# A change to a kernel

A Trainium2 kernel in raw Bass. Each change is traced through the code before it is run; then its result is given, and at the end why.

## The inputs

From the reference program:

~~~python
D_MODEL = 2048
BATCH = 1
SEQ = 256
DEPTH = 1
HEAD_DIM = 64
ATTN_WIDTH = D_MODEL // 2
N_Q_HEADS = ATTN_WIDTH // HEAD_DIM
N_KV_HEADS = N_Q_HEADS // 4
GQA_GROUP = N_Q_HEADS // N_KV_HEADS
N_BRANCH = 3
CMP_LEN = 32
CMP_STRIDE = 16
CMP_OVERLAP = CMP_LEN // CMP_STRIDE
SLC_LEN = 64
SLC_TOPK = 16
WINDOW = 512
Q_BLOCK = 64
CONV_CHANNELS = D_MODEL - ATTN_WIDTH
CONV_TAPS = 31
D_MIX = ATTN_WIDTH + CONV_CHANNELS
D_FF = ((8 * D_MODEL // 3 + 255) // 256) * 256
FFN_CONV_TAPS = 3
N_BUCKETS = 32
MAX_DISTANCE = 128
NORM_EPS = 1e-6
NEG_INF = -1e30
Q_COLS = ATTN_WIDTH
KV_COLS = N_BRANCH * 2 * N_KV_HEADS * HEAD_DIM
GATE_COLS = N_BRANCH * N_Q_HEADS
CONV_IN_COLS = 2 * CONV_CHANNELS
IN_COLS = Q_COLS + KV_COLS + GATE_COLS + CONV_IN_COLS
MLA_HEADS = 8
MLA_Q_RANK = 512
MLA_KV_RANK = 256
MLA_NOPE_DIM = 128
MLA_ROPE_DIM = 64
MLA_QK_DIM = MLA_NOPE_DIM + MLA_ROPE_DIM
MLA_V_DIM = 128
MLA_WIDTH = MLA_HEADS * MLA_V_DIM
ROPE_THETA = 10000.0
Q_BLOCK_2 = 128
def setup_inputs(seed=0):
    out = dict(first_inputs(seed))
    for name, value in second_inputs(seed + 1).items():
        if name != "x":
            out[name + "_2"] = value
    return out
def setup_inputs(seed=0):
    import zlib
    import numpy as np
    out = dict(_drawn_inputs(seed))
    spreads = {}
    factors = {'mix_norm_g': 4.098,
     'conv_b': 4.257,
     'conv_ln_g': 4.16,
     'conv_ln_b': 8.0,
     'ffn_norm_g': 3.388,
     'ffn_conv_b': 6.464,
     'b_ada_2': 2.714,
     'g_pre_mix_2': 3.229,
     'g_post_mix_2': 5.002,
     'g_q_2': 8.0,
     'g_kv_2': 8.0,
     'g_gla_2': 18.528,
     'g_pre_ffn_2': 4.539,
     'g_post_ffn_2': 21.602}
    for name, (base, spread) in spreads.items():
        noise = np.random.default_rng([zlib.crc32(name.encode()), seed]).standard_normal(out[name].shape)
        drawn = base * np.exp(spread * noise) if base else spread * noise
        out[name] = __import__('jax').numpy.asarray(drawn.astype(out[name].dtype))
    for name, factor in factors.items():
        out[name] = (out[name] * factor).astype(out[name].dtype)
    return out
~~~

## The kernel

This version passes the check below. Parts that the changes do not touch are left out, as marked.

~~~python
import concourse.bass as bass
from concourse import mybir
from contextlib import ExitStack
import numpy as np
F32 = mybir.dt.float32
F32R = mybir.dt.float32r
I32 = mybir.dt.int32
ALU = mybir.AluOpType
ACT = mybir.ActivationFunctionType
AX = mybir.AxisListType
P = 128
T = 256
TT = T // P
D = 2048
KD = D // P
HALF = 1024
HEADS, KV_HEADS, GQA, DH = 16, 4, 4, 64
CMP_LEN, CMP_STRIDE = 32, 16
NCMP = T // CMP_STRIDE - CMP_LEN // CMP_STRIDE + 1
N_BRANCH = 3
BUCKETS, MAX_DISTANCE = 32, 128
CONV_TAPS, CONV_CH = 31, 1024
CONV_TILES = CONV_CH // P
DFF = 5632
FF_TILES = DFF // P
FF_HALF = FF_TILES // 2
EPS = 1e-6
MASKED = -1e30
MLA_HEADS, Q_RANK, KV_RANK, NOPE, ROPE = 8, 512, 256, 128, 64
ROPE2 = ROPE // 2
MLA_SCALE = float(np.float32((NOPE + ROPE) ** -0.5))
GLA_HEADS, GLA_K, GLA_V, GLA_CHUNK, GATE_RANK = 4, 128, 256, 64, 16
# ... lines 33 to 41 left out
    for pair in range(KV_HEADS // 2):
# ... lines 43 to 47 left out
def query_place(h):
    hk, g = divmod(h, GQA)
    return (hk // 2) * GQA + g, DH * (hk % 2)
MIX_ORDER = [*range(KD // 2, KD), *range(KD // 2)]
class Plan:
# ... lines 53 to 68 left out
    def put_ada(self):
        v, half, kt = self.ada.pop(0)
# ... lines 71 to 89 left out
    def project(self, key, mat, col, n, k0=0, nk=KD, order=None):
        self.groups[key] = [self.piece(mat, kt, col, n) for kt in order or range(k0, k0 + nk)]
# ... lines 92 to 102 left out
def make_plan():
    p = Plan()
    kv = HEADS * DH
    for s in range(2):
        for j in range(2):
            p.project(("cmp", s, j), "w_in", kv + 256 * s + P * j, P)
    p.raw("cmp_w1", "cmp_w1", 2 * CMP_LEN * DH // CHUNK)
    for br in (1, 2):
        for j in range(2):
            p.project(("key", br, j), "w_in", kv + 512 * br + P * j, P)
    for j in range(8):
        p.project(("query", j), "w_in", P * j, P)
    p.project("value", "w_in_v", 0, 512)
    gates = kv + N_BRANCH * 512
    p.project("gates", "w_in", gates, N_BRANCH * HEADS)
    conv = gates + N_BRANCH * HEADS
    p.pool_rate = 0.34
    for j in range(CONV_TILES):
# ... lines 121 to 127 stand in the diff
            p.project(("up_a", j), "w_up", P * j, P)
            p.project(("up_g", j), "w_up", DFF + P * j, P)
        for n in range(4):
            p.project(("down1", half, n), "w_down", 512 * n, 512, FF_HALF * half, FF_HALF)
    p.finish_ada()
    p.pool_rate = 0.0
    p.project("c_q", "w_in_2", 0, Q_RANK)
    p.project("c_kv", "w_in_2_kv", 0, KV_RANK + ROPE + GATE_RANK)
    at = Q_RANK + KV_RANK + ROPE
    for h in range(GLA_HEADS):
        p.project(("gla_q", h), "w_in_2", at + P * h, P)
    at += GLA_HEADS * GLA_K
    for h in range(GLA_HEADS):
        p.project(("gla_k", h), "w_in_2", at + P * h, P)
    at += GLA_HEADS * GLA_K
    for n in range(2):
        p.project(("gla_v", n), "w_in_2", at + 512 * n, 512)
# ... lines 145 to 161 left out
    for half in range(2):
# ... lines 163 to 165 left out
        for n in range(4):
            p.project(("down2", half, n), "w_ffn_down", 512 * n, 512, FF_HALF * half, FF_HALF)
# ... lines 168 to 170 left out
def fields(sizes):
    at, out = 0, {}
    for name, n in sizes:
        out[name] = (at, at + n)
        at += n
    out["_width"] = at
    return out
LASTING = fields([
    ("identity", P), ("ones", P), ("causal", 2 * P), ("mix_norm_g", KD), ("ffn_norm_g", KD),
    ("final_norm_g", KD), ("g_pre_mix", KD), ("g_post_mix", KD), ("g_pre_ffn", KD),
    ("g_post_ffn", KD), ("b_ada", 6 * KD), ("c", KD), ("ffn_conv_w", 3 * 2 * FF_TILES),
# ... lines 182 to 192 stand in the diff
PHASE2 = fields([
    ("w_gate_up", GLA_HEADS * GLA_K), ("chunk_restart", T), ("inv_freq", ROPE2),
    ("chunk_causal", P),
])
class Line:
    def __init__(self, sem, name):
        self.sem, self.name, self.count, self.seen, self.steps = sem, name, 0, {}, []
    def wait(self, *tokens):
        for t in tokens:
# ... lines 202 to 206 left out
            name, sem, value = t
            if self.seen.get(name, 0) < value:
                self.seen[name] = value
                self.steps.append(lambda e, s=sem, v=value: e.wait_ge(s, v))
    def do(self, step, *after, signal=True):
        self.wait(*after)
        if not signal:
            self.steps.append(step)
            return None
        self.count += 1
        self.steps.append(lambda e: step(e).then_inc(self.sem, 1))
        return self.name, self.sem, self.count
    def play(self, engine):
        for step in self.steps:
            step(engine)
def two_blocks(nc, WEIGHTS, X, PARAMS, PARAMS1, PARAMS2, POSITIONS, OUT):
    plan = make_plan()
    widths = chunk_widths(plan)
    starts = [P * s for s in np.concatenate([[0], np.cumsum(widths)]).tolist()]
    ctx = ExitStack()
    with ctx:
        base = -(-nc.sbuf_base // 64) * 64
        at = {}
        cursor = base
        LAST_BYTES = -(-LASTING["_width"] * 4 // 64) * 64
        PHASE_BYTES = -(-max(PHASE1["_width"], PHASE2["_width"]) * 4 // 64) * 64
        for name, size in (
            ("raw", RAW_SLOTS * CHUNK * 4), ("hi", PART_SLOTS * CHUNK * 4), ("lo", PART_SLOTS * CHUNK * 4),
            ("h", 2 * KD * T * 4), ("mid", 2 * FF_HALF * T * 4), ("x", TT * D * 4), ("wide", TT * D * 4),
            ("acc", 2 * HALF * 4), ("last", LAST_BYTES), ("phase", PHASE_BYTES), ("stat", 2048),
        ):
# ... lines 238 to 244 stand in the diff
        w_hi = place("w_hi", "hi", 0, [P, PART_SLOTS, CHUNK], F32R)
        w_lo = place("w_lo", "lo", 0, [P, PART_SLOTS, CHUNK], F32R)
        h_hi = place("h_hi", "h", 0, [P, KD, T], F32R)
        h_lo = place("h_lo", "h", KD * T * 4, [P, KD, T], F32R)
        mix_hi = place("mix_hi", "mid", 0, [P, KD, T], F32R)
        mix_lo = place("mix_lo", "mid", KD * T * 4, [P, KD, T], F32R)
        ff_hi = place("ff_hi", "mid", 0, [P, FF_HALF, T], F32R)
        ff_lo = place("ff_lo", "mid", FF_HALF * T * 4, [P, FF_HALF, T], F32R)
        mid_tail = 2 * KD * T * 4
# ... lines 254 to 256 left out
        lasting = place("lasting", "last", 0, [P, LASTING["_width"]])
# ... lines 258 to 261 left out
        identity, ones, causal = param("identity"), param("ones"), param("causal")
# ... lines 263 to 268 left out
        banks = [ctx.enter_context(nc.psum_tensor(f"bank{b}", [P, 512], F32)) for b in range(8)]
        bank_read = [None] * 8
# ... lines 271 to 273 left out
        PE = Line(sem("pe_done"), "pe")
        DVE = Line(sem("dve_done"), "dve")
        ACTE = Line(sem("act_done"), "act")
        POOL = Line(sem("pool_done"), "pool")
        SP = Line(sem("sp_done"), "sp")
        raw_sems = [sem(f"raw_landed{i}") for i in range(RAW_SLOTS)]
        def load(name, dst, src, *after, line=None):
            s = sem(name)
            (line or SP).wait(*after)
            (line or SP).steps.append(lambda e: e.dma_start(dst, src).then_inc(s, 16))
# ... lines 284 to 294 left out
        def load_chunks():
            while state["loaded"] < len(widths):
# ... lines 297 to 303 left out
                SP.steps.append(lambda e, d=dst, s=src, k=i % RAW_SLOTS: e.dma_start(d, s).then_inc(raw_sems[k], 16))
                state["loaded"] += 1
        def split(dst_hi, dst_lo, src, *after, rest=DVE):
            hi = ACTE.do(lambda e: e.activation(dst_hi, src, ACT.Copy), *after)
            return rest.do(lambda e: e.tensor_tensor(dst_lo, src, dst_hi.bitcast(F32), ALU.subtract), hi)
# ... lines 309 to 325 left out
        def ada_step(i, src):
            _, kt, col, _ = plan.chunks[i][0]
            v, half = col // D, (col % D) // HALF
# ... lines 329 to 341 left out
        def ada_reduce(v, half, slot, acc_done):
# ... lines 343 to 349 left out
            lo, hi = LASTING["b_ada"][0] + v * KD + half * n, LASTING["b_ada"][0] + v * KD + (half + 1) * n
# ... lines 351 to 366 left out
        def projection(key, n, out_of, outs, act_hi, act_lo, after, tile):
            got = plan.groups[key]
            base_k = min(kt for _, _, kt in got)
            last = None
            for at_piece, (i, off, kt) in enumerate(got):
                prepare(i)
                k = kt - base_k
                hi, lo = parts(i, off, n)
                ends = pieces_left[i] == 1
                first_k, last_k = at_piece == 0, at_piece == len(got) - 1
                need = after(k) if callable(after) else after
                for o, out in enumerate(outs):
                    if tile:
                        a_hi, a_lo = act_hi[:, k, :], act_lo[:, k, :]
                        trio = ((hi, a_hi), (hi, a_lo), (lo, a_hi))
                    else:
                        a_hi, a_lo = act_hi[:, k, o * P:(o + 1) * P], act_lo[:, k, o * P:(o + 1) * P]
                        trio = ((a_hi, hi), (a_hi, lo), (a_lo, hi))
                    for q, (s, m) in enumerate(trio):
                        final = o == len(outs) - 1 and q == 2
                        last = PE.do(lambda e, s=s, m=m, out=out, st=first_k and q == 0, en=last_k and q == 2:
                                     e.matmul(out, s, m, start=st, stop=en),
                                     part_of[i][1], need, [bank_read[b] for b in out_of] if first_k else None,
                                     signal=final and (ends or last_k))
                if ends:
                    piece_used(i, last)
                    prepare(i + AHEAD)
                    if not last_k:
                        yield
                else:
                    pieces_left[i] -= 1
# ... lines 398 to 408 stand in the diff
            outs = [banks[b][:, 0:n] for b in pair]
            return outs, pair, (yield from projection(key, n, list(pair), outs, act_hi, act_lo, after, False))
        def finish(steps):
            while True:
                try:
# ... lines 414 to 421 stand in the diff
            def __init__(self, *stages):
                self.stages = list(stages)
            def step(self, n=1):
                while n > 0 and self.stages:
                    try:
                        next(self.stages[0])
                        n -= 1
                    except StopIteration:
                        self.stages.pop(0)
            def finish(self):
                while self.stages:
                    self.step()
        def odd_bank():
            b = ODD_BANKS[turn["odd"] % 2]
            turn["odd"] += 1
            return b
# ... lines 438 to 448 left out
        class RowSquares:
# ... lines 450 to 452 left out
            def add(self, tt, n, src, after):
# ... lines 454 to 463 left out
        def transpose_split(src, nk, gain, shift, dst_hi, dst_lo, work, work_free, after, dst_free=None):
            done = []
            for k in range(nk):
# ... lines 467 to 470 left out
                g, hi, lo = gain(k), dst_hi(k), dst_lo(k)
# ... lines 472 to 487 left out
        def norm_to_h(rs, rs_done, after, gain, shift, work, work_free, wide_free, extra=None):
# ... lines 489 to 500 left out
        phase1 = place("phase1", "phase", 0, [P, PHASE1["_width"]])
        params1_landed = load("params1_landed", phase1[:, :], PARAMS1)
        load_chunks()
        def param1(name):
            a, b = PHASE1[name]
            return phase1[:, a:b]
        work1 = place("work1", "free", 0, [P, 2, T])
        work1_free = [None, None]
        silu_c = stats(KD)
        silu_c_done = ACTE.do(lambda e: e.activation(silu_c, param("c"), ACT.Silu), params_landed)
        g1 = param("mix_norm_g")
        rs, rs_done = rms_factors(lambda tt: x[:, tt, :], D, lambda tt: wide[:, tt, :], lambda tt: x_landed[tt])
        h_ready = norm_to_h(rs, rs_done, x_landed, lambda k: g1[:, k:k + 1], None, work1, work1_free, rs_done, params_landed)
# ... lines 514 to 525 stand in the diff
        POOL.steps.append(lambda e: e.dma_start(rows_dram.rearrange("h (p w) -> h p w", p=P),
                                              table[:, :].unsqueeze(1).to_broadcast([HEADS, P, ROW])).then_inc(rows_written, 16))
        along = rows_dram[:, P - 1:P - 1 + P * (ROW - 1)].rearrange("h (p w) -> p h w", w=ROW - 1)[:, :, 0:T]
        bias_landed = ("bias_landed", sem("bias_landed"), 16)
# ... lines 530 to 544 stand in the diff
        for s in range(2):
            for j in range(2):
                out, b, t = tile(("cmp", s, j), h_hi, h_lo, h_of)
                for half in range(2):
                    add = pos[:, s, half * CMP_STRIDE:(half + 1) * CMP_STRIDE].unsqueeze(1).to_broadcast([P, T // CMP_STRIDE, CMP_STRIDE])
                    u = DVE.do(lambda e, s=s, j=j, half=half, out=out, add=add: e.tensor_tensor(
                        tokens[:, s, half, j, :].rearrange("p (n l) -> p n l", l=CMP_STRIDE),
# ... lines 552 to 559 stand in the diff
        per = CHUNK // DH
        for s in range(2):
            b = odd_bank()
            for l in range(CMP_LEN):
                i = chunks_w1[(s * CMP_LEN + l) // per]
                for base_p in (0, DH):
                    rows = slice(base_p, base_p + DH)
                    w1_ap = raw[rows, i % RAW_SLOTS, (l % per) * DH:(l % per + 1) * DH]
                    half, within = divmod(l, CMP_STRIDE)
                    first = half * CMP_STRIDE + within
                    moving = tokens[rows, s, half, :, first:first + CMP_STRIDE * (NCMP - 1) + 1:CMP_STRIDE]
                    t = PE.do(lambda e, b=b, rows=rows, w1_ap=w1_ap, moving=moving, l=l: e.matmul(
                        banks[b][rows, 0:2 * NCMP].rearrange("p (j n) -> p j n", j=2), w1_ap, moving, start=l == 0, stop=l == CMP_LEN - 1),
                        arrived(i), tokens_done[2 * s + 1], bank_read[b],
                        signal=base_p == DH and l % per == per - 1)
                if l % per == per - 1:
                    released[i] = t
            prepare(chunks_w1[2 * s + 1])
            load_chunks()
            t = ACTE.do(lambda e, s=s, b=b: e.activation(hidden[:, s, :], banks[b][:, 0:2 * NCMP], ACT.Silu), t)
            bank_read[b] = t
            b2 = odd_bank()
            if s == 0:
                for base_p in (0, DH):
# ... lines 584 to 590 stand in the diff
                    base_p = DH * (hk % 2)
                    rows = slice(base_p, base_p + DH)
                    j = hk // 2
                    u = PE.do(lambda e, b=b2, rows=rows, hk=hk, j=j: e.matmul(banks[b][0:NCMP, hk * DH:(hk + 1) * DH], hidden[rows, 1, j * NCMP:(j + 1) * NCMP],
                                                                             w2[rows, 1, :], start=True, stop=True), t, u, bank_read[b2])
                vcmp_done = bank_read[b2] = DVE.do(lambda e, b=b2: e.tensor_copy(vcmp[:, :, :].rearrange("p h d -> p (h d)"), banks[b][0:NCMP, 0:KV_HEADS * DH]), u)
        w1_used = t
        keys = place("keys", "mid", mid_tail + 8192, [P, 2, 2, T])
        queries = place("queries", "mid", mid_tail, [P, 8, T])
        values = place("values", FR, 10240, [P, TT, 2, KV_HEADS * DH])
        gates = place("gates", FR, 14336, [P, TT, HEADS, N_BRANCH])
        for br in range(2):
            for j in range(2):
                out, b, t = tile(("key", br + 1, j), h_hi, h_lo, h_of)
                keys_done = bank_read[b] = ACTE.do(lambda e, br=br, j=j, out=out: e.activation(keys[:, br, j, :], out, ACT.Copy), t)
        for j in range(8):
            out, b, t = tile(("query", j), h_hi, h_lo, h_of)
            queries_done = bank_read[b] = ACTE.do(lambda e, j=j, out=out: e.activation(queries[:, j, :], out, ACT.Copy, scale=DH ** -0.5), t)
        outs, pair, t = group("value", 512, h_hi, h_lo, h_of)
# ... lines 610 to 636 stand in the diff
        t = DVE.do(lambda e: e.tensor_tensor(cmp_p[:, :, :], cmp_p[:, :, :], cmp_max.unsqueeze(2).to_broadcast([P, NU, NCMP]), ALU.subtract), t)
        t = ACTE.do(lambda e: e.activation(flat, flat, ACT.Exp), t)
        t = DVE.do(lambda e: e.tensor_reduce(cmp_sum, cmp_p[:, :, :], AX.X, ALU.add), t)
        t = DVE.do(lambda e: e.reciprocal(cmp_coef, cmp_sum), t)
        t = DVE.do(lambda e: e.tensor_tensor(cmp_coef.rearrange("p (t h) -> p t h", t=TT), cmp_coef.rearrange("p (t h) -> p t h", t=TT),
                                             gates[:, :, :, 0], ALU.mult), t, gates_done)
# ... lines 643 to 655 stand in the diff
        mix_ready = [None] * KD
        def unit_scores(u):
            h, tt = units[u]
            n = P * (tt + 1)
            j, base_p = query_place(h)
            rows = slice(base_p, base_p + DH)
            hk = h // GQA
            b = u % 2
            for br in range(2):
                t = PE.do(lambda e, br=br: e.matmul(banks[b][:, br * n:(br + 1) * n], queries[rows, j, tt * P:(tt + 1) * P],
                                                    keys[rows, br, hk // 2, 0:n], start=True, stop=True),
                          queries_done, keys_done, bank_read[b], signal=br == 1)
            s = scores[u % 3][:, :, 0:n]
            add = bias[:, h, T - n:T].unsqueeze(1).to_broadcast([P, 2, n])
            t = DVE.do(lambda e: e.tensor_tensor(s, banks[b][:, 0:2 * n].rearrange("p (b c) -> p b c", b=2), add, ALU.add),
                       t, unit_free["scores"][u % 3], bias_done[-1])
# ... lines 672 to 702 left out
        def unit_output(u, ct, wt):
# ... lines 704 to 706 left out
            base_p = DH * (h % 2)
            rows = slice(base_p, base_p + DH)
# ... lines 709 to 711 left out
            for br in range(2):
                for sb in range(nb):
                    end = br == 1 and sb == nb - 1
                    t = PE.do(lambda e, br=br, sb=sb, end=end: e.matmul(out, values[:, sb, br, hk * DH:(hk + 1) * DH],
                                                                        weights_T[:, br * nb + sb, :], start=False, stop=end),
                              wt, values_done, signal=end)
            unit_free["T"] = unit_free["cmp_T"] = t
            cols = slice(tt * P, (tt + 1) * P)
            t = split(mix_hi[rows, h // 2, cols], mix_lo[rows, h // 2, cols], out, t)
            bank_read[b] = mix_ready[h // 2] = t
        pad_done = [DVE.do(lambda e, s=s: e.memset(conv_u[:, s, 0:PAD], 0.0), w1_used) for s in range(4)]
        conv_w = param1("conv_w").rearrange("p (j t) -> p j t", j=CONV_TILES)
        conv_b = param1("conv_b")
        y_done = [None] * CONV_TILES
        u_ready = [None] * CONV_TILES
        ln_mean = place("ln_mean", FR, 16640, [P, T])
        ln_rs = place("ln_rs", FR, 16640 + 1024, [P, T])
        ln_q = place("ln_q", FR, 8960, [P, T])
        ln_sq = place("ln_sq", "mid", (KD // 2) * T * 4, [P, CONV_TILES, T])
# ... lines 731 to 744 stand in the diff
                    yield
                last = {}
                for tap in (PAD, *range(PAD)):
                    for j in (j0, j0 + 1):
                        u, y, w = conv_u[:, j % 4, tap:tap + T], conv_y[:, j, :], conv_w[:, j, tap:tap + 1]
                        if tap == PAD:
                            last[j] = DVE.do(lambda e, u=u, y=y, w=w, j=j: e.tensor_scalar(y, u, w, conv_b[:, j:j + 1], ALU.mult, ALU.add), u_ready[j])
                        else:
                            last[j] = DVE.do(lambda e, u=u, y=y, w=w: e.scalar_tensor_tensor(y, u, w, y, ALU.mult, ALU.add), last[j])
                        yield
                y_done[j0], y_done[j0 + 1] = last[j0], last[j0 + 1]
        def conv_norm():
            for j in range(CONV_TILES):
                t = PE.do(lambda e, j=j: e.matmul(banks[6][:, 0:T], ones, conv_y[:, j, :], start=j == 0, stop=j == CONV_TILES - 1),
                          y_done[j], bank_read[6], signal=j == CONV_TILES - 1)
            t = ACTE.do(lambda e: e.activation(ln_mean[:, :], banks[6][:, 0:T], ACT.Copy, scale=1.0 / CONV_CH), t, cmp_p_done)
# ... lines 761 to 815 left out
        def residual_groups(name, act_hi, act_lo, after, add_to, squares=None):
            done = [None, None]
            for n in range(4):
                outs, pair, t = group((*name, n), 512, act_hi, act_lo, after)
# ... lines 820 to 826 left out
        def fresh_groups(name, act_hi, act_lo, after, dst_of, dst_free, squares=None):
            done = [None, None]
            for n in range(4):
                outs, pair, t = group((*name, n), 512, act_hi, act_lo, after)
# ... lines 831 to 837 left out
        junk = place("junk", FR, 10240, [P, 512])
        squares = RowSquares(junk[:, :], [attention_done, conv_done])
        x_done = residual_groups(("out1",), mix_hi, mix_lo, lambda k: mix_ready[k], x, squares)
        work2 = place("work2", FR, 0, [P, 2, T])
# ... lines 842 to 844 left out
        ff_w = param("ffn_conv_w").rearrange("p (j t) -> p j t", t=3)
        ff_b = param("ffn_conv_b")
        ffn_a = place("ffn_a", FR, 2048, [P, 2, T])
        ffn_g = place("ffn_g", FR, 4096, [P, 2, T])
        ff_free = [conv_done, conv_done]
        def conv3(out, b, t, y, j, free):
            t = ACTE.do(lambda e: e.activation(y, out, ACT.Identity, scale=ff_w[:, j, 2:3], bias=ff_b[:, j:j + 1]), t, free)
            t = DVE.do(lambda e: e.scalar_tensor_tensor(y[:, 1:T], out[:, 0:T - 1], ff_w[:, j, 1:2], y[:, 1:T], ALU.mult, ALU.add), t)
# ... lines 853 to 872 stand in the diff
        run_deferred(True)
        phase2 = place("phase2", "phase", 0, [P, PHASE2["_width"]])
        params2_landed = load("params2_landed", phase2[:, :], PARAMS2, conv_done)
        positions = place("positions", "phase", -(-PHASE2["_width"] * 4 // 64) * 64, [P, TT], I32)
        positions_landed = load("positions_landed", positions[:, :], POSITIONS, conv_done)
        def param2(name):
            a, b = PHASE2[name]
            return phase2[:, a:b]
        def broadcast_row(vec, diag, diag_free, vec_done):
            done = []
            for q in range(4):
                for k in range(4):
                    t = DVE.do(lambda e, q=q, k=k: e.tensor_scalar(diag[:, q % 2, k * P:(k + 1) * P], identity, vec(4 * q + k), None, ALU.mult),
                               diag_free[q % 2], vec_done)
                diag_free[q % 2] = t = PE.do(lambda e, q=q: e.matmul(banks[q][:, :], ones, diag[:, q % 2, :], start=True, stop=True), t, bank_read[q])
                done.append(t)
# ... lines 889 to 920 left out
        outs, pair, t = group("c_q", Q_RANK, h_hi, h_lo, h_of)
        c_q_done, c_kv_done = [None] * TT, [None] * TT
        for tt in range(TT):
            c_q_done[tt] = bank_read[pair[tt]] = ACTE.do(lambda e, tt=tt, out=outs[tt]: e.activation(c_q[:, tt, :], out, ACT.Copy), t, acc_free)
        outs, pair, t = group("c_kv", KV_RANK + ROPE + GATE_RANK, h_hi, h_lo, h_of)
        for tt in range(TT):
# ... lines 927 to 936 left out
        for tt in range(TT):
# ... lines 938 to 942 left out
        for bits in (7, 8, 8, 24):
            m, ex = np.frexp(rest)
            part = float(np.ldexp(np.round(m * 2 ** bits), int(ex) - bits))
# ... lines 946 to 978 left out
        for tt in range(TT):
# ... lines 980 to 983 left out
        def rope(src1, src2, dst1, dst2, heads, tt, after, temps):
            cos_b = cosine[:, tt, :].unsqueeze(1).to_broadcast([P, heads, ROPE2])
            sin_b = sine[:, tt, :].unsqueeze(1).to_broadcast([P, heads, ROPE2])
            ta, tb = temps
# ... lines 988 to 997 left out
        for tt in range(TT):
# ... lines 999 to 1011 left out
        C = GLA_CHUNK
        decayed = [None] * GLA_HEADS
        decay_work_free = [down_done, down_done]
        def decays():
            for h in range(GLA_HEADS):
# ... lines 1017 to 1022 left out
                bg = b_gate[:, h:h + 1]
# ... lines 1024 to 1054 left out
        for name, dst, func in (("gla_v", gla_v, ACT.Copy), ("gla_r", gla_o, ACT.Silu)):
            for n in range(2):
                steps = group_steps((name, n), 512, h_hi, h_lo, h_of)
                while True:
                    try:
                        next(steps)
                    except StopIteration as end:
                        outs, pair, t = end.value
# ... lines 1063 to 1080 left out
        def gla():
            for h in range(GLA_HEADS):
# ... lines 1083 to 1092 left out
                for tt in range(TT):
                    a_done = DVE.do(lambda e, tt=tt, at_=at_: e.copy_predicated(at_[:, tt, :], keep, banks[7][:, tt * P:(tt + 1) * P]), t, before, at_zero)
# ... lines 1095 to 1097 left out
                for n in range(N_CHUNKS - 1):
                    b = 6 + n % 2
                    rows = slice(C * (n % 2), C * (n % 2) + C)
# ... lines 1101 to 1110 left out
                for tt in range(TT):
# ... lines 1112 to 1115 left out
                    for n in (2 * tt, 2 * tt + 1):
                        if n == 0:
                            continue
                        rows = slice(C * (n % 2), C * (n % 2) + C)
# ... lines 1120 to 1147 left out
        outs, pair, t = group("q_rope", MLA_HEADS * ROPE, cq_hi, cq_lo, lambda k: cq_ready[k])
        linear.step(1)
        for tt in range(TT):
# ... lines 1151 to 1172 left out
        for n in range(2):
            outs, pair, t = group(("mla_v", n), 512, ckv_hi, ckv_lo, lambda k: ckv_ready[k])
# ... lines 1175 to 1186 left out
        def latent_scores(u):
# ... lines 1188 to 1190 left out
            rows = slice(ROPE * (h % 2), ROPE * (h % 2) + ROPE)
# ... lines 1192 to 1240 left out
        def gated_residual(gate_v, squares, folded_token, diag_free):
# ... lines 1242 to 1244 left out
            after = RowSquares(junk[:, :], squares.last[1])
# ... lines 1246 to 1263 left out
        for half in range(2):
            ff_done = []
            for j in range(FF_HALF * half, FF_HALF * (half + 1)):
                s = j % 2
                out_g, bg, t = tile(("gate", j), h_hi, h_lo, h_of)
# ... lines 1269 to 1271 left out
                jj = j - FF_HALF * half
                t = sw_free[s] = split(ff_hi[:, jj, :], ff_lo[:, jj, :], sw_g[:, s, :], t)
                ff_done.append(t)
            after = lambda k, d=ff_done: d[k]
# ... lines 1276 to 1285 left out
        for tt in range(TT):
            SP.wait(x_done[tt])
            SP.steps.append(lambda e, tt=tt: e.dma_start(OUT[tt * P:(tt + 1) * P, :], x[:, tt, :]).then_inc(stored, 16))
        SP.wait(("stored", stored, 16 * TT))
        assert state["prepared"] == state["loaded"] == len(widths), state
        assert not any(pieces_left[i] for i in range(len(widths)) if plan.kinds[i] == "split")
# ... lines 1292 to 1307 left out
def bucket_of(distance):
    n = np.maximum(distance, 0)
    exact = BUCKETS // 2
    nf = np.maximum(n, 1).astype(np.float32)
    large = exact + (np.log(nf / np.float32(exact)) / np.float32(np.log(MAX_DISTANCE / exact)) * (BUCKETS - exact)).astype(np.int32)
    return np.where(n < exact, n, np.minimum(large, BUCKETS - 1))
# ... lines 1314 to 1321 left out
def layout(i):
# ... lines 1323 to 1350 left out
    p, c = np.arange(P)[:, None], np.arange(2 * P)[None, :]
    conv_w = lambda w: w.T.reshape(-1, P, w.shape[0]).transpose(1, 0, 2).reshape(P, -1)
    lasting = pack(LASTING, {
        "identity": np.eye(P), "ones": np.ones((P, P)),
        "causal": np.where(P + p - c >= 0, 0.0, MASKED),
        "mix_norm_g": by_partition(i["mix_norm_g"][0]), "ffn_norm_g": by_partition(i["ffn_norm_g"][0]),
        "final_norm_g": by_partition(i["final_norm_g"]), "g_pre_mix": by_partition(i["g_pre_mix_2"][0]),
        "g_post_mix": by_partition(i["g_post_mix_2"][0]), "g_pre_ffn": by_partition(i["g_pre_ffn_2"][0]),
        "g_post_ffn": by_partition(i["g_post_ffn_2"][0]), "b_ada": by_partition(i["b_ada_2"][0]),
        "c": by_partition(i["c_2"][0]), "ffn_conv_w": conv_w(i["ffn_conv_w"][0]),
        "ffn_conv_b": by_partition(i["ffn_conv_b"][0]), "g_q": by_partition(i["g_q_2"][0]),
# ... lines 1362 to 1375 stand in the diff
        "conv_ln_g": by_partition(i["conv_ln_g"][0]), "conv_ln_b": by_partition(i["conv_ln_b"][0]),
        "any_block": (np.arange(T) >= CMP_LEN - 1).astype(np.float32).reshape(TT, P).T,
    })
    q, k = np.arange(P)[None, :], np.arange(P)[:, None]
    same = (q // GLA_CHUNK == k // GLA_CHUNK) & (k <= q)
    inv_freq = (1.0 / (np.float32(10000.0) ** (np.arange(0, ROPE, 2, dtype=np.float32) / np.float32(ROPE)))).astype(np.float32)
    phase2 = pack(PHASE2, {
        "w_gate_up": i["w_gate_up_2"][0], "inv_freq": np.broadcast_to(inv_freq, (P, ROPE2)),
        "chunk_restart": np.broadcast_to((np.arange(T) % GLA_CHUNK != 0).astype(np.float32), (P, T)),
        "chunk_causal": same.astype(np.float32),
    })
    return {
        "weights": weights, "x": np.ascontiguousarray(i["x"][0]), "params": lasting, "params1": phase1,
        "params2": phase2, "positions": np.ascontiguousarray(i["positions_2"][0].reshape(TT, P).T),
    }
def kernel(**inputs):
# ... lines 1392 to 1395 left out
    args = [nc.dram_tensor(name, a.shape, mybir.dt.from_np(a.dtype), kind="ExternalInput").ap()
# ... lines 1397 to 1401 left out
~~~

## The check

Each version is built for the chip and then run in the instruction-level simulator with its race detector on. The run must end, and the outputs must be finite and agree with the reference within bounds. A version can fail by a data race, a semaphore race, a deadlock, NaN or inf, wrong values, a read of memory that it has not written, or a refusal by the build. The simulator fills memory that was never written with NaN and refuses most reads of bytes that still belong to an earlier tile.

## Change 1, to the kernel above

~~~diff
--- before.py
+++ after.py
@@ -121,7 +121,7 @@
         p.project(("conv_a", j), "w_in", conv + P * j, P)
         p.project(("conv_g", j), "w_in", conv + CONV_CH + P * j, P)
     for n in range(4):
-        p.project(("out1", n), "w_out", 512 * n, 512, order=MIX_ORDER)
+        p.project(("out1", n), "w_out", 512 * n, 512)
         p.ada_until(3 * 2 * KD, 0.35)
     for half in range(2):
         for j in range(FF_HALF * half, FF_HALF * (half + 1)):
@@ -182,11 +182,9 @@
     ("ffn_conv_b", 2 * FF_TILES), ("g_q", Q_RANK // P), ("g_kv", KV_RANK // P),
     ("b_gate", GLA_HEADS), ("g_gla", GLA_V // P),
 ])
-N_DIST = 2 * T
-DIST0 = 2 * P - 1
 ROW = 3 * P
 PHASE1 = fields([
-    ("one_hot", N_DIST), ("one_hot_down", ROW), ("rel_bias", HEADS), ("cmp_w2", 2 * DH), ("cmp_pos", 2 * CMP_LEN),
+    ("one_hot", ROW), ("rel_bias", HEADS), ("cmp_w2", 2 * DH), ("cmp_pos", 2 * CMP_LEN),
     ("conv_w", CONV_TILES * CONV_TAPS), ("conv_b", CONV_TILES), ("conv_ln_g", CONV_TILES),
     ("conv_ln_b", CONV_TILES), ("any_block", TT),
 ])
@@ -238,7 +236,7 @@
             at[name] = cursor
             cursor += size
         at["free"] = cursor
-        assert nc.sbuf_usable_end - cursor >= 19 * 1024, nc.sbuf_usable_end - cursor
+        assert nc.sbuf_usable_end - cursor >= 19968 + 2048, nc.sbuf_usable_end - cursor
         def place(name, region, offset, shape, dt=F32):
             return nc.alloc_sbuf_tensor_at(name, shape, dt, offset=at[region] + offset)
         raw = place("raw", "raw", 0, [P, RAW_SLOTS, CHUNK])
@@ -398,11 +396,11 @@
             return last
         turn = {"tile": 0, "group": 0, "odd": 0}
         use = {"tile": (4, 5, 2, 3), "group": ((0, 1), (2, 3))}
-        def tile_steps(key, act_hi, act_lo, after):
+        def tile_steps(key, act_hi, act_lo, after, n=P):
             b = use["tile"][turn["tile"] % len(use["tile"])]
             turn["tile"] += 1
-            out = banks[b][:, 0:T]
-            return out, b, (yield from projection(key, P, [b], [out], act_hi, act_lo, after, True))
+            out = banks[b][0:n, 0:T]
+            return out, b, (yield from projection(key, n, [b], [out], act_hi, act_lo, after, True))
         def group_steps(key, n, act_hi, act_lo, after):
             pair = use["group"][turn["group"] % len(use["group"])]
             turn["group"] += 1
@@ -414,8 +412,8 @@
                     next(steps)
                 except StopIteration as end:
                     return end.value
-        def tile(*args):
-            return finish(tile_steps(*args))
+        def tile(*args, **named):
+            return finish(tile_steps(*args, **named))
         def group(*args):
             return finish(group_steps(*args))
         class Beside:
@@ -514,12 +512,11 @@
         h_of = lambda k: h_ready[k]
         FR = "free"
         bias = place("bias", "wide", 0, [P, HEADS, T])
-        cmp_bias = place("cmp_bias", FR, 16640, [P, TT * HEADS * NCMP])
         table = place("table", FR, 10240, [HEADS, ROW])
         rows_dram = nc.dram_tensor("bias_rows", (HEADS, P * ROW), F32, kind="Internal").ap()
-        one_hot, rel = param1("one_hot"), param1("rel_bias")
+        rel = param1("rel_bias")
         K1 = BUCKETS + 1
-        t = PE.do(lambda e: e.matmul(banks[0][0:HEADS, 0:ROW], rel[0:K1, :], param1("one_hot_down")[0:K1, :], start=True, stop=True), params1_landed)
+        t = PE.do(lambda e: e.matmul(banks[0][0:HEADS, 0:ROW], rel[0:K1, :], param1("one_hot")[0:K1, :], start=True, stop=True), params1_landed)
         t = bank_read[0] = DVE.do(lambda e: e.tensor_copy(table[:, :], banks[0][0:HEADS, 0:ROW]), t)
         rows_written = sem("bias_rows_written")
         POOL.wait(t)
@@ -530,15 +527,6 @@
         POOL.wait(("bias_rows", rows_written, 16), h_ready[-1])
         POOL.steps.append(lambda e: e.dma_start(bias[:, :, :], along).then_inc(bias_landed[1], 16))
         bias_done = [bias_landed]
-        b = 0
-        for tt in range(TT):
-            for n in range(NCMP):
-                a = DIST0 + tt * P - (n * CMP_STRIDE + CMP_LEN - 1)
-                lo = tt * HEADS * NCMP + n
-                t = PE.do(lambda e, a=a, lo=lo: e.matmul(banks[0][:, lo:lo + HEADS * NCMP - NCMP + 1:NCMP],
-                                                         one_hot[0:K1, a:a + P], rel[0:K1, :], start=True, stop=True),
-                          bank_read[0], signal=n == NCMP - 1)
-        cmp_bias_done = bank_read[0] = DVE.do(lambda e: e.tensor_copy(cmp_bias[:, :], banks[0][:, 0:TT * HEADS * NCMP]), t)
         tokens = place("tokens", FR, 2048, [P, 2, 2, 2, T])
         pos = param1("cmp_pos").rearrange("p (s l) -> p s l", s=2)
         tokens_done = []
@@ -552,8 +540,9 @@
                         out.rearrange("p (n l) -> p n l", l=CMP_STRIDE), add, ALU.add), t, params1_landed)
                 bank_read[b] = u
                 tokens_done.append(u)
-        hidden = place("hidden", FR, 16640 + 1920, [P, 2, 2 * NCMP])
-        kcmp = place("kcmp", FR, 16640 + 1920 + 256, [P, 2 * NCMP])
+        hidden = place("hidden", FR, 16640 + 1920 - 256, [P, 2, 2 * NCMP])
+        kcmp = place("kcmp", FR, 16640 + 1920, [P, 2, 2, NCMP])
+        kcmp_zero = DVE.do(lambda e: e.memset(kcmp[:, :, :, :], 0.0))
         vcmp = place("vcmp", FR, 16640 + 1920 + 384, [NCMP, KV_HEADS, DH])
         w2 = param1("cmp_w2").rearrange("p (s e) -> p s e", s=2)
         chunks_w1 = plan.groups["cmp_w1"]
@@ -584,7 +573,10 @@
                     rows = slice(base_p, base_p + DH)
                     u = PE.do(lambda e, b=b2, rows=rows: e.matmul(banks[b][rows, 0:2 * NCMP], w2[rows, 0, :], hidden[rows, 0, :], start=True, stop=True),
                               t, bank_read[b2])
-                kcmp_done = bank_read[b2] = DVE.do(lambda e, b=b2: e.tensor_copy(kcmp[:, :], banks[b][:, 0:2 * NCMP]), u)
+                for at_head in range(2):
+                    rows = slice(DH * at_head, DH * at_head + DH)
+                    kcmp_done = bank_read[b2] = DVE.do(lambda e, b=b2, rows=rows, at_head=at_head: e.tensor_copy(
+                        kcmp[rows, :, at_head, :], banks[b][rows, 0:2 * NCMP].rearrange("p (j n) -> p j n", j=2)), u, kcmp_zero)
             else:
                 u = None
                 for hk in (0, 2, 1, 3):
@@ -610,27 +602,31 @@
         for tt in range(TT):
             values_done = bank_read[pair[tt]] = ACTE.do(
                 lambda e, tt=tt, out=outs[tt]: e.activation(values[:, tt, :, :].rearrange("p b c -> p (b c)"), out, ACT.Copy), t, ("bias_rows", rows_written, 16))
-        outs, pair, t = group("gates", N_BRANCH * HEADS, h_hi, h_lo, h_of)
+        NG = N_BRANCH * HEADS
+        gates_T = place("gates_T", FR, 0, [NG, T])
+        out, b, t = tile("gates", h_hi, h_lo, h_of, n=NG)
+        gates_T_done = bank_read[b] = ACTE.do(lambda e, out=out: e.activation(gates_T[:, :], out, ACT.Sigmoid), t, w1_used)
         for tt in range(TT):
-            gates_done = bank_read[pair[tt]] = ACTE.do(
-                lambda e, tt=tt, out=outs[tt]: e.activation(gates[:, tt, :, :].rearrange("p h b -> p (h b)"), out, ACT.Sigmoid), t)
+            b = odd_bank()
+            t = PE.do(lambda e, tt=tt, b=b: e.transpose(banks[b][:, 0:NG], gates_T[:, tt * P:(tt + 1) * P], identity[0:NG, 0:NG]), gates_T_done, bank_read[b])
+            gates_done = bank_read[b] = ACTE.do(lambda e, tt=tt, b=b: e.activation(gates[:, tt, :, :].rearrange("p h b -> p (h b)"), banks[b][:, 0:NG], ACT.Copy), t)
         NU = TT * HEADS
         cmp_p = place("cmp_p", FR, 14336 + 384, [P, NU, NCMP])
         b = ODD_BANKS[0]
-        t = None
-        by_rows = sorted((query_place(h)[1], h, tt) for h in range(HEADS) for tt in range(TT))
-        for at_h, (base_p, h, tt) in enumerate(by_rows):
-                j = query_place(h)[0]
-                rows = slice(base_p, base_p + DH)
-                u = tt * HEADS + h
-                pair_j = h // GQA // 2
-                half_done = t if at_h == NU // 2 else None
-                t = PE.do(lambda e, b=b, j=j, rows=rows, u=u, tt=tt, pair_j=pair_j: e.matmul(
-                    banks[b][:, u * NCMP:(u + 1) * NCMP], queries[rows, j, tt * P:(tt + 1) * P],
-                    kcmp[rows, pair_j * NCMP:(pair_j + 1) * NCMP], start=True, stop=True),
-                    queries_done, kcmp_done, half_done, bank_read[b], signal=at_h in (NU // 2 - 1, NU - 1))
+        into = banks[b][:, 0:NU * NCMP].rearrange("p (u n) -> p u n", n=NCMP)
+        for tt in range(TT):
+            for j in range(HEADS // 2):
+                h = (2 * (j // GQA)) * GQA + j % GQA
+                t = PE.do(lambda e, tt=tt, j=j, u=tt * HEADS + h: e.matmul(
+                    into[:, u:u + GQA + 1:GQA, :], queries[:, j, tt * P:(tt + 1) * P], kcmp[:, j // GQA, :, :], start=True, stop=True),
+                    queries_done, kcmp_done, bank_read[b], signal=(tt, j) == (TT - 1, HEADS // 2 - 1))
         flat = cmp_p[:, :, :].rearrange("p u n -> p (u n)")
-        t = DVE.do(lambda e: e.tensor_tensor(flat, banks[6][:, 0:NU * NCMP], cmp_bias[:, :], ALU.add), t, cmp_bias_done)
+        END = CMP_LEN - 1
+        cmp_scores = banks[6][:, 0:NU * NCMP].rearrange("p (u n) -> p u n", n=NCMP)
+        SEEN = (T - 1 - END - P) // CMP_STRIDE + 1
+        m = DVE.do(lambda e: e.memset(cmp_p[:, 0:HEADS, SEEN:NCMP], MASKED))
+        m = DVE.do(lambda e: e.tensor_tensor(cmp_p[:, 0:HEADS, 0:SEEN], cmp_scores[:, 0:HEADS, 0:SEEN], bias[:, :, P + END::CMP_STRIDE], ALU.add), t, bias_done[-1], m)
+        t = DVE.do(lambda e: e.tensor_tensor(cmp_p[:, HEADS:NU, :], cmp_scores[:, HEADS:NU, :], bias[:, :, END::CMP_STRIDE], ALU.add), t, m)
         bank_read[b] = t
         cmp_max, cmp_sum, cmp_coef = stats(NU), stats(NU), stats(NU)
         t = DVE.do(lambda e: e.tensor_reduce(cmp_max, cmp_p[:, :, :], AX.X, ALU.max), t)
@@ -643,13 +639,13 @@
         some = param1("any_block").unsqueeze(2).to_broadcast([P, TT, HEADS])
         t = DVE.do(lambda e: e.tensor_tensor(cmp_coef.rearrange("p (t h) -> p t h", t=TT), cmp_coef.rearrange("p (t h) -> p t h", t=TT), some, ALU.mult), t)
         cmp_p_done = DVE.do(lambda e: e.tensor_tensor(cmp_p[:, :, :], cmp_p[:, :, :], cmp_coef.unsqueeze(2).to_broadcast([P, NU, NCMP]), ALU.mult), t)
-        scores = [place("scores0", FR, 0, [P, 2, T]), place("scores1", FR, 2048, [P, 2, T]), place("scores2", "phase", 0, [P, 2, T])]
+        scores = [place("scores0", FR, 0, [P, 2, T]), place("scores1", FR, 2048, [P, 2, T]), place("scores2", FR, 19968, [P, 2, T])]
         weights_T = place("weights_T", FR, 4096, [P, 4, P])
         cmp_T = place("cmp_T", FR, 6144, [NCMP, P])
         conv_u = place("conv_u", "mid", (KD + KD // 2) * T * 4, [P, 4, T + CONV_TAPS - 1 + 2])
         PAD = CONV_TAPS - 1
         conv_y = place("conv_y", "acc", 0, [P, CONV_TILES, T])
-        sig = place("sig", FR, 8960, [P, T])
+        sig = place("sig", "mid", (KD + KD // 2) * T * 4 + 4608, [P, 2, T])
         neg_max, row_sum, coef = stats(2 * NU), stats(2 * NU), stats(2 * NU)
         unit_free = {"scores": [[w1_used, cmp_p_done]] * 3, "T": w1_used, "cmp_T": w1_used}
         units = [(h, tt) for h in range(HEADS) for tt in range(TT)]
@@ -731,14 +727,13 @@
         def conv_project():
             for j in range(CONV_TILES):
                 out_a, ba, ta = yield from tile_steps(("conv_a", j), h_hi, h_lo, h_of)
+                a_done = bank_read[ba] = ACTE.do(lambda e, j=j, out_a=out_a: e.activation(conv_u[:, j % 4, PAD:PAD + T], out_a, ACT.Copy), ta, y_done[j - 4], pad_done[3])
                 yield
                 out_g, bg, tg = yield from tile_steps(("conv_g", j), h_hi, h_lo, h_of)
-                s = ACTE.do(lambda e, out_g=out_g: e.activation(sig[:, :], out_g, ACT.Sigmoid), tg, u_ready[j - 1], w1_used)
-                bank_read[bg] = s
+                s = bank_read[bg] = ACTE.do(lambda e, j=j, out_g=out_g: e.activation(sig[:, j % 2, :], out_g, ACT.Sigmoid), tg, u_ready[j - 2])
+                yield
                 u = conv_u[:, j % 4, PAD:PAD + T]
-                u_ready[j] = bank_read[ba] = DVE.do(lambda e, u=u, out_a=out_a: e.tensor_tensor(u, out_a, sig[:, :], ALU.mult),
-                                                    s, ta, y_done[j - 4], pad_done[3])
-                yield
+                u_ready[j] = DVE.do(lambda e, u=u, j=j: e.tensor_tensor(u, u, sig[:, j % 2, :], ALU.mult), s, a_done)
         def conv_taps():
             for j0 in range(0, CONV_TILES, 2):
                 while u_ready[j0 + 1] is None:
@@ -853,20 +848,41 @@
             t = DVE.do(lambda e: e.scalar_tensor_tensor(y[:, 2:T], out[:, 0:T - 2], ff_w[:, j, 0:1], y[:, 2:T], ALU.mult, ALU.add), t)
             bank_read[b] = t
             return t
-        mid_free = PE_last = None
+        def ffn_tail(j, ff_done):
+            s = j % 2
+            ya, yg = ff_conv[j]
+            t = ACTE.do(lambda e, s=s: e.activation(ffn_g[:, s, :], ffn_g[:, s, :], ACT.Silu), yg)
+            t = DVE.do(lambda e, s=s: e.tensor_tensor(ffn_a[:, s, :], ffn_a[:, s, :], ffn_g[:, s, :], ALU.mult), t, ya)
+            yield
+            jj = j % FF_HALF
+            t = ff_free[s] = split(ff_hi[:, jj, :], ff_lo[:, jj, :], ffn_a[:, s, :], t)
+            ff_done.append(t)
+        ff_conv = {}
+        def ffn_conv(j, ff_done, a, g):
+            s = j % 2
+            ya = conv3(*a, ffn_a[:, s, :], j, ff_free[s])
+            yield
+            ff_conv[j] = ya, conv3(*g(), ffn_g[:, s, :], FF_TILES + j, ff_free[s])
+            yield
+            yield from ffn_tail(j, ff_done)
         for half in range(2):
             ff_done = []
+            following = Beside()
             for j in range(FF_HALF * half, FF_HALF * (half + 1)):
-                s = j % 2
-                out, b, t = tile(("up_a", j), h_hi, h_lo, h_of)
-                ya = conv3(out, b, t, ffn_a[:, s, :], j, ff_free[s])
-                out, b, t = tile(("up_g", j), h_hi, h_lo, h_of)
-                yg = conv3(out, b, t, ffn_g[:, s, :], FF_TILES + j, ff_free[s])
-                t = ACTE.do(lambda e, s=s: e.activation(ffn_g[:, s, :], ffn_g[:, s, :], ACT.Silu), yg)
-                t = DVE.do(lambda e, s=s: e.tensor_tensor(ffn_a[:, s, :], ffn_a[:, s, :], ffn_g[:, s, :], ALU.mult), t, ya)
-                jj = j - FF_HALF * half
-                t = ff_free[s] = split(ff_hi[:, jj, :], ff_lo[:, jj, :], ffn_a[:, s, :], t)
-                ff_done.append(t)
+                made = {}
+                for part in ("a", "g"):
+                    steps = tile_steps(("up_" + part, j), h_hi, h_lo, h_of)
+                    while True:
+                        try:
+                            next(steps)
+                        except StopIteration as end:
+                            made[part] = end.value
+                            break
+                        following.step(1)
+                    if part == "a":
+                        following.step(1)
+                        following.stages.append(ffn_conv(j, ff_done, made["a"], lambda made=made: made["g"]))
+            following.finish()
             squares = RowSquares(junk[:, :], squares.last[1]) if half else squares
             x_done = residual_groups(("down1", half), ff_hi, ff_lo, lambda k, d=ff_done: d[k], x, squares if half else None)
         prepare(plan.groups["c_q"][0][0] - 1)
@@ -1362,14 +1378,14 @@
         "g_kv": by_partition(i["g_kv_2"][0]), "b_gate": by_partition(i["b_gate_2"][0]),
         "g_gla": by_partition(i["g_gla_2"][0]),
     })
-    distance = np.arange(N_DIST) - DIST0
-    one_hot = np.zeros((BUCKETS + 1, N_DIST), np.float32)
-    one_hot[bucket_of(distance), np.arange(N_DIST)] = distance >= 0
+    distance = 2 * P - 1 - np.arange(ROW)
+    one_hot = np.zeros((BUCKETS + 1, ROW), np.float32)
+    one_hot[bucket_of(distance), np.arange(ROW)] = distance >= 0
     one_hot[BUCKETS] = distance < 0
     rel = np.concatenate([i["rel_bias"], np.full((1, HEADS), MASKED, np.float32)], 0)
     twice = lambda a: np.concatenate([a, a], 0)
     phase1 = pack(PHASE1, {
-        "one_hot": one_hot, "one_hot_down": one_hot[:, [DIST0 + 2 * P - 1 - j for j in range(ROW)]], "rel_bias": rel,
+        "one_hot": one_hot, "rel_bias": rel,
         "cmp_w2": twice(i["cmp_w2"][0].transpose(1, 0, 2).reshape(DH, -1)),
         "cmp_pos": twice(i["cmp_pos"][0].transpose(2, 0, 1).reshape(DH, -1)),
         "conv_w": conv_w(i["conv_w"][0]), "conv_b": by_partition(i["conv_b"][0]),
~~~

### Trace

1. The diff, hunk by hunk.
   - `out1` loses `order=MIX_ORDER`.
   - PHASE1 loses 512 columns, and `one_hot` becomes 384 wide.
   - The space assert becomes 22016 bytes.
   - `tile_steps` gains `n`.
   - The `cmp_bias` matmuls on bank 0 go.
   - `hidden` and `kcmp` move, and `kcmp` becomes a zeroed [P,2,2,15].
   - Gates go through a [48,T] tile and two transposes on odd banks.
   - Compressed scores become 16 full-K matmuls into bank 6, biased from `bias`.
   - `scores2` moves to free+19968 and `sig` to "mid", doubled.
   - Conv `a` is evacuated by ScalarE.
   - FFN post-processing is delayed through `Beside`.
   - The host one-hot table is reversed.

2. Order of `out1`. `projection` takes `k = kt - base_k` with base 0, and `mix_ready[k]` is complete when `residual_groups` is called. The sum over k covers the same 16 terms. The wait falls first on mix_ready[0], set by attention, which does not depend on `out1`. Closed.

3. PHASE widths. PHASE1 = 384+16+128+64+248+24+2 = 866 columns, 3464 bytes. PHASE2 = 512+256+32+128 = 928 columns, 3712 bytes, exactly 58*64. PHASE_BYTES was 5568 (1378 columns) and is now 3712. `positions` sits at phase + 3712, which was inside the region and is now byte 0 of "stat". It covers stat columns 0 and 1. Does anything live hold those columns when the DMA lands? The `stats` allocator is left out. The first printed call is `silu_c = stats(KD)`, whose readers are presumably the adaptive steps. All chunks before `c_q` are prepared by `prepare(plan.groups["c_q"][0][0] - 1)` before the load is emitted. SP issues in order, and its chunk loads appear to wait on releases of the slots they reuse (lines left out). If `stats` bumps from 0, columns 0 and 1 are silu_c's kt 0 and 1. Those would be read well before the last ada chunks, and dead afterwards. The overlap is real, but whether it does harm rests on hidden lines.

4. Space. CHUNK is 1024, from four `cmp_w1` chunks. Apart from slots the regions sum to 32768+45056+16384+16384+8192+4416+3712+2048 = 128960. The requirement grows by 2560 while the phase shrinks by 1856, a net 704 bytes. Slot counts and the usable end are left out, so the total cannot be formed.

5. Free region. `hidden` is 18304..18544, `kcmp` 18560..18800, `vcmp` 18944..19968, `scores2` 19968..22016, and `cmp_p` 14720..16640. These are disjoint. `ln_rs` (17664..18688) overlaps hidden and kcmp. Its predecessor `ln_mean` waits `cmp_p_done`, which follows the PE reads of kcmp. Closed.

6. `kcmp`. The memset precedes both copies, which wait `kcmp_zero`. Rows 0..63 fill [:, :, 0, :] and rows 64..127 fill [:, :, 1, :], leaving a block-diagonal operand with zeros and no NaN. For j=5: j//4=1, h=2*4+1=9, and `query_place(9)` is (5, 0). Head 13 is (5, 64). The output step of GQA gives u and u+4, which is right. For j=0 the pair is heads 0 and 4, for j=7 heads 11 and 15. Each matmul is start=True on its own columns with no accumulation, so clearing the bank's bits harms nothing. The removed `half_done` separated row tiles, and full K uses one row tile. Bank 6 waits `bank_read[6]`, the tt=0 gate copy.

7. Bias index. The DRAM walk 127+p*383+w lands in table column 127-p+w, whose distance is 255-(127-p+w) = 128+p-w. For tt=1 key 31+16n is column 31+16n, and `END::16` gives 15 columns. For tt=0 the column is 159+16n, ending at 255, so 7 columns, and SEEN = 96//16+1 = 7. Blocks n>=7 end at token 143 or later, unseen by queries 0..127, and are memset to MASKED. The bank read waits `t` and `bias_done[-1]`. Rows without a block stay finite and are zeroed by `any_block`. Both DVE writes are chained through `m`. Closed.

8. Gates. Stationary is [128,48], moving T, output [48,256] in partitions 0..47. `gates_T` holds free 0..1024, the old `work1`, and its write waits `w1_used`. The transpose gives [128,48] with identity[0:48,0:48]. `scores0` reuses those bytes after `cmp_p_done`, which depends on `gates_done`. Closed.

9. Conv. `sig` is mid 29184..31232, just after `conv_u` (24576+4608) and below mid_tail 32768. It overlaps part of mix_lo for k 12..14, written only after the LayerNorm, so after every `u_ready`. ScalarE's write to `sig` waits `u_ready[j - 2]`. At j=0 and 1 that is None, and those slots are fresh. `conv_u` is written by ScalarE after `y_done[j - 4]` and `pad_done[3]`, and the in-place product waits `s` and `a_done`. Is `y_done[0]` already set when j=4 emits its copy? With two yields inside each tile, since each spans three chunks, project yields per j stay at 6. The read of y_done[0] now comes after 26 yields, where it came after 29. Taps for pair 0 can start after 12 yields, formerly 11. That leaves 14 project steps for 62 tap yields, so about 4.4 taps per step are needed. The total of 248 taps over 48 steps is about 5.2, a plausible rate. The driver lines are left out.

10. FFN. Each tile of sixteen 128-wide pieces fills two chunks, so it yields once if aligned. For j: the g mid-yield runs conv3(a). At j+1, the a mid-yield runs conv3(g), with `made["g"]` present, and the step after a runs Silu and the product. The g mid-yield then finishes the split, pops, and starts conv3(a) of j+1. Each bank is read before its reuse two or more tiles later. `ff_free[s]` from j is set before j+2 reads it. `following.finish()` completes all 22 entries before `down1`. Second-half writes to `ff_hi` follow up-matmuls issued after the first `down1`; the Trainium skill (TensorE page) states that MATMULs start and complete in program order. Closed, given the chunk alignment, whose packing lines are left out.

11. Weighing. Every printed dependency closes. The riskiest new access is the `positions` DMA onto stat columns 0 and 1. What appears to close it is the preparation of every chunk before `c_q` before that load, with SP in order behind the slot releases. After it come the earlier `y_done[j - 4]` read and the thin space margin. If the first bites, it would be a data race or wrong values. Nothing printed makes a failure certain, so a pass is the likelier result.

Verdict before the run: it passes the check (chance of passing: 64 in 100).

### Result

The version failed with a data race.

~~~text
RaceCondition: Single-core race (core 0)
READ(stat_62) without proper synchronization with prior op WRITE(positions_94) that updates positions_landed to 16, but this READ only waited on positions_landed >= 0. The prior op is SDMA packets on HWDGE queue of SP (qSPDynamicHW) engines 0,1,2,3,4,5,6,7,8,9,10,11,12,13,14,15 (#484 on engine 0).
Prior Instruction I-1089 :  SP DMACopy out=[dt.int32@positions_94_set:[[2, 128], [1, 2]]] in=[dt.int32@positions_set:[[2, 128], [1, 2]]] queue=qSPDynamicHW mode=Copy oob_is_err=True cce_op=AluOpType.bypass single_packet=False ant_dge_precooked=True  update:S[positions_landed]+=16
Current Instruction I-2251 :  PL TensorTensor wait:S[pool_done]>=121 out=[dt.float32@stat_62_set+331:[[512, 128], [1, 1]]] in=[dt.float32@stat_62_set+331:[[512, 128], [1, 1]], dt.float32@stat_62_set:[[512, 128], [1, 1]]] op=AluOpType.pow  update:S[pool_done]++1
~~~

## Trying a fix

Step 3 found the overlap: `positions` begins at stat byte 0. Prior I-1089 writes it; current I-2251 reads stat_62 column 0, beside column 331, as a `pow` operand, so column 0 is live. A repair must reserve 8 bytes; the tail of "last" has 16 spare, leaving the space total unchanged.

~~~diff
--- before.py
+++ after.py
@@ -227,5 +227,5 @@
         at = {}
         cursor = base
-        LAST_BYTES = -(-LASTING["_width"] * 4 // 64) * 64
+        LAST_BYTES = -(-(LASTING["_width"] + TT) * 4 // 64) * 64
         PHASE_BYTES = -(-max(PHASE1["_width"], PHASE2["_width"]) * 4 // 64) * 64
         for name, size in (
@@ -890,5 +890,5 @@
         phase2 = place("phase2", "phase", 0, [P, PHASE2["_width"]])
         params2_landed = load("params2_landed", phase2[:, :], PARAMS2, conv_done)
-        positions = place("positions", "phase", -(-PHASE2["_width"] * 4 // 64) * 64, [P, TT], I32)
+        positions = place("positions", "last", LASTING["_width"] * 4, [P, TT], I32)
         positions_landed = load("positions_landed", positions[:, :], POSITIONS, conv_done)
         def param2(name):
~~~

LASTING has 1100 columns, so `positions` takes bytes 4400 to 4408 and LAST_BYTES stays 4416. No printed tile holds those bytes, the int32 start is aligned, and every region keeps its base, so the space assert sees the same total. The stat columns are no longer written by the load. The remaining risk is a left-out tile in "phase" past byte 3712, or a later fault that the race hid. Chance of passing: 86 in 100.

The patched version was refused by the build.

~~~text
AssertionError: SBUF tensor positions_94 offset=201136 not aligned to 32
  line 1415, in kernel: two_blocks(nc, *args, out)
  line 892, in two_blocks: positions = place("positions", "last", LASTING["_width"] * 4, [P, TT], I32)
  line 241, in place: return nc.alloc_sbuf_tensor_at(name, shape, dt, offset=at[region] + offset)
~~~

### A second try, on top of the first

The first try's cause stands untested, since the build refused the patch before any run; the patch fell short. It reserved 8 bytes but ignored the allocator's 32-byte alignment: "last" starts at 201136 - 4400 = 196736, and 4400 is not a multiple of 32. The next aligned offset, 4416, is already the end of the region, so its 16 spare bytes cannot hold `positions`. The tile goes back to phase + 3712, which is aligned, and "phase" must reserve it. Sixteen more columns after PHASE2 give 944 columns and 3776 bytes, so `positions` ends at 3720 and "stat" begins 56 bytes later. Column 0, the `pow` operand, is then outside the DMA's bytes. Before change 1, PHASE1's larger width gave this room by accident.

~~~diff
--- before.py
+++ after.py
@@ -227,6 +227,6 @@
         at = {}
         cursor = base
-        LAST_BYTES = -(-(LASTING["_width"] + TT) * 4 // 64) * 64
-        PHASE_BYTES = -(-max(PHASE1["_width"], PHASE2["_width"]) * 4 // 64) * 64
+        LAST_BYTES = -(-LASTING["_width"] * 4 // 64) * 64
+        PHASE_BYTES = -(-max(PHASE1["_width"], PHASE2["_width"] + 16) * 4 // 64) * 64
         for name, size in (
             ("raw", RAW_SLOTS * CHUNK * 4), ("hi", PART_SLOTS * CHUNK * 4), ("lo", PART_SLOTS * CHUNK * 4),
@@ -890,5 +890,5 @@
         phase2 = place("phase2", "phase", 0, [P, PHASE2["_width"]])
         params2_landed = load("params2_landed", phase2[:, :], PARAMS2, conv_done)
-        positions = place("positions", "last", LASTING["_width"] * 4, [P, TT], I32)
+        positions = place("positions", "phase", -(-PHASE2["_width"] * 4 // 64) * 64, [P, TT], I32)
         positions_landed = load("positions_landed", positions[:, :], POSITIONS, conv_done)
         def param2(name):
~~~

"phase" starts at 201152, so "stat" moves to 204928 and "free" to 206976, both multiples of 64. `positions` ends before "stat", which removes the race. The total grows by 64 bytes: the assert now needs a usable end of 228992. If that end is 224 KiB, or 229376, 384 bytes remain. A later fault hidden by the race, such as in the conv or FFN order, is the remaining risk. Chance of passing: 88 in 100.

The patched version passed the check.

The run confirms that `positions` in its own 64 bytes behind PHASE2 removes the race, and that the space assert still holds; the patched version was not run on a chip. The patch cures the fault by disjoint bytes and adds no wait. It gives up 64 bytes of SBUF and no part of the change. In the first try's forecast, "the int32 start is aligned" is false for the allocator, which asks for 32 bytes.

## Why change 1 failed

The deciding rule is that live buffers need disjoint bytes, and it comes from the code's own arithmetic: `PHASE_BYTES` took the larger of two widths and left out the tile placed behind PHASE2. Before the change, PHASE1's 1378 columns made the region 5568 bytes, which left 1856 bytes beyond PHASE2's 3712. The load names only `conv_done`, and nothing printed orders it against readers of "stat". The refusal of the first try adds a second rule, from the build's message: an SBUF tensor placed as this kernel's `place` does must start at a multiple of 32 bytes.

A chip would probably be harmed too (not run). The DMA really replaces the operand's bytes, and the message names no later writer before the read. Waiting on the semaphore would order the accesses but would not restore the value.

The trace in hindsight. Step 3 found the exact overlap, "now byte 0 of "stat"", then excused it. It guessed that columns 0 and 1 belonged to `silu_c = stats(KD)`, because that is the first printed `stats` call, and that they were dead by then. The run showed column 0 still read after the load.

The printed code already gave the stronger fact. `place("positions", "phase", ...)` runs past a region whose size omits it, into "stat", which other values share. No printed wait ties that load to readers of "stat".

Step 11 then rested the pass on SP queue order and slot releases. Those can order only the readers whose completion they imply, and say nothing about other tenants of "stat". It did call the spill the riskiest new access and named a data race or wrong values as the form, but it should have taken it as a fault and predicted a failure. The sums in steps 3 and 4 hold. The patched version adds 64 bytes to the space and still passes the assert, so the space worry of step 4 did not come true.

To carry over. When a change shrinks the larger of two layouts sharing a region, recompute the end of every buffer placed behind the smaller one. If one spills into a neighbouring region, treat it as a fault unless every use of the old values in those bytes is shown to end before the new write starts, and every later write there to follow the last read of the new values. When moving it, check the allocator's alignment as well as the spare bytes.
